# A change to a kernel

A Trainium2 kernel in Tile. Each change is traced through the code before it is run; then its result is given, and at the end why.

## The inputs

From the reference program:

~~~python
D_MODEL = 1024
BATCH = 1
SEQ = 256
DEPTH = 1
PLE_DIM = 256
N_DIFF_HEADS = 8
DIFF_HEAD_DIM = 64
DIFF_V_DIM = 2 * DIFF_HEAD_DIM
N_RET_HEADS = 4
RET_KEY_DIM = 128
RET_VAL_DIM = 2 * RET_KEY_DIM
D_FF = 4 * D_MODEL
Q_BLOCK = 128
RET_CHUNK = 128
EPS = 1e-6
DIFF_QK_W = N_DIFF_HEADS * 2 * DIFF_HEAD_DIM
DIFF_V_W = N_DIFF_HEADS * DIFF_V_DIM
RET_QK_W = N_RET_HEADS * RET_KEY_DIM
RET_V_W = N_RET_HEADS * RET_VAL_DIM
IN_SPLITS = (DIFF_QK_W, DIFF_QK_W, DIFF_V_W,
             RET_QK_W, RET_QK_W, RET_V_W, RET_V_W,
             D_MODEL, D_MODEL)
D_IN = sum(IN_SPLITS)
N_MIXERS = 2
MLSTM_HEADS = 4
MLSTM_DQK = D_MODEL // (2 * MLSTM_HEADS)
MLSTM_DV = D_MODEL // MLSTM_HEADS
MLSTM_QK = MLSTM_HEADS * MLSTM_DQK
MLSTM_V = MLSTM_HEADS * MLSTM_DV
MLSTM_IN = 2 * MLSTM_QK + 2 * MLSTM_V + 2 * MLSTM_HEADS
CHUNK = 64
SCONV_WIDTH = D_MODEL
CONV_K = 3
D_FF_2 = 2816
_drawn_inputs = setup_inputs
def setup_inputs(seed=0):
    out = dict(first_inputs(seed))
    for name, value in second_inputs(seed + 1).items():
        if name != "x":
            out[name + "_2"] = value
    return out
def setup_inputs(seed=0):
    import zlib
    import numpy as np
    out = dict(_drawn_inputs(seed))
    spreads = {}
    factors = {'lam_k1': 3.012,
     'lam_q2': 3.145,
     'g_diff_sub': 4.529,
     'g_ple': 29.309,
     'l0_mlstm_head_norm_2': 5.396,
     'l0_norm_ffn_2': 4.13,
     'l0_ffn_conv_b_2': 4.197,
     'final_norm_2': 8.725,
     'g_ret_sub': 6.646}
    for name, (base, spread) in spreads.items():
        noise = np.random.default_rng([zlib.crc32(name.encode()), seed]).standard_normal(out[name].shape)
        drawn = base * np.exp(spread * noise) if base else spread * noise
        out[name] = __import__('jax').numpy.asarray(drawn.astype(out[name].dtype))
    for name, factor in factors.items():
        out[name] = (out[name] * factor).astype(out[name].dtype)
    return out
~~~

## The kernel

This version passes the check below. Parts that the changes do not touch are left out, as marked.

~~~python
import math
from contextlib import ExitStack
import numpy as np
import concourse.bass as bass
import concourse.tile as tile
from concourse import mybir
from concourse._compat import with_exitstack
F32 = mybir.dt.float32
F32R = mybir.dt.float32r
ACTF = mybir.ActivationFunctionType
ALU = mybir.AluOpType
AXX = mybir.AxisListType.X
P = 128
T = 256
D = 1024
EPS = 1e-6
LAM_INIT = 0.8 - 0.6 * math.exp(-0.3 * 0)
LNEXP = "natural_log_exp_and_others"
NBUF = 6
NRAW = 5
NWARM = 9
NRAWUP = 2
JOINT = (("q0", "k0"), ("wo0", "wo1"), ("f1_0", "f1_1"), ("pg0", "pg1"), ("mq0", "mk0"), ("mw0", "mw1"), ("ug0", "uv0"))
NUP = 2816 // 256
NPAR = 65 + 176 + 2
GAINS = [
# ... lines 27 to 32 left out
    def slab(name, w, k0, nk, cl):
        index[name] = len(slabs)
        slabs.append((name, w, k0, nk, cl))
# ... lines 36 to 87 left out
def block_kernel(ctx: ExitStack, tc: tile.TileContext, I, out):
    nc = tc.nc
    V, S, G, TE = nc.vector, nc.scalar, nc.gpsimd, nc.tensor
    const = ctx.enter_context(tc.tile_pool(name="const", bufs=1))
    wpool = ctx.enter_context(tc.tile_pool(name="w", bufs=3))
    big = ctx.enter_context(tc.tile_pool(name="big", bufs=11))
    work = ctx.enter_context(tc.tile_pool(name="work", bufs=2))
    psum = ctx.enter_context(tc.tile_pool(name="psum", bufs=4, space=bass.MemoryType.PSUM))
    def bigt(name, dt=F32, cols=2048):
        return big.tile([P, 2056], dt, tag="big", name=name)[:, 0:cols]
    def c8(t):
        return t.rearrange("p (c t) -> p c t", t=T)
    def mmbank(name):
        return psum.tile([P, 512], F32, tag="mm", name=name)
    def aux(name):
        return psum.tile([P, 512], F32, tag="aux", name=name)
    def wk(name, cols, tag=None, bufs=2, parts=P):
        return work.tile([parts, cols], F32, tag=tag or name, name=name, bufs=bufs)
    def b2(ap):
        return ap.unsqueeze(1).to_broadcast([P, 2, T])
    def pr(ap):
        return ap.rearrange("p (c t) -> p c t", c=2)
    slabs, index, order = _plan()
    NS = len(slabs)
# ... lines 112 to 116 left out
    def geometry(i):
        name, w, k0, nk, cl = slabs[i]
        return nk // 2, 64 if name == "mg" else 2048 // nk
    def dma_to(n):
        while state["dma"] < min(n, len(order)):
            i, s = order[state["dma"]]
            name, w, k0, nk, cl = slabs[i]
            kk, cw = geometry(i)
            raw = wpool.tile([P, 1024], F32, tag="raw", name=f"raw_{name}_{s}", bufs=NRAW)
            v = raw[:, 0:kk * cw].rearrange("p (k n) -> p k n", k=kk)
            nc.sync.dma_start(out=raw[:, 0:kk * cw], in_=I["w"][state["dma"], :, 0:kk * cw])
            raw_t[i, s] = v
            state["dma"] += 1
    def high_to(n):
        while state["high"] < min(n, len(order)):
            i, s = order[state["high"]]
            kk, cw = geometry(i)
            dma_to(state["high"] + 1)
            hi = wpool.tile([P, 1024], F32R, tag="hi", name=f"hi_{slabs[i][0]}_{s}", bufs=NBUF)
            hi_t[i, s] = hi[:, 0:kk * cw].rearrange("p (k n) -> p k n", k=kk)
            S.activation(hi_t[i, s], raw_t[i, s], ACTF.Copy)
            state["high"] += 1
    def split_to(n):
        while state["split"] < min(n, len(order)):
            i, s = order[state["split"]]
            kk, cw = geometry(i)
            high_to(state["split"] + 1)
            raw = raw_t.pop((i, s))
            lo = wpool.tile([P, 1024], F32R, tag="lo", name=f"lo_{slabs[i][0]}_{s}", bufs=NBUF)
            lo_t[i, s] = lo[:, 0:kk * cw].rearrange("p (k n) -> p k n", k=kk)
            V.tensor_tensor(out=lo_t[i, s], in0=raw, in1=hi_t[i, s].bitcast(F32), op=ALU.subtract)
            state["split"] += 1
            dma_to(state["split"] + NRAW)
    def advance(gen):
        try:
            next(gen)
            return True
        except StopIteration:
            return False
    def slot():
        high_to(state["done"] + NBUF)
        pending[:] = [(i, g) for i, g in pending if advance(g)]
        split_to(state["done"] + NBUF)
        while state["done"] < len(order) and order[state["done"]] in used:
            state["done"] += 1
    STAT = 10 ** 6
    def drain(upto=None):
        while True:
            now = [(i, g) for i, g in pending if upto is None or i <= upto]
            if not now:
                return
            for e in now:
                if not advance(e[1]):
                    pending.remove(e)
    def later(i, f):
        def gen():
            r = f()
            if r is not None:
                yield from r
        pending.append((i, gen()))
    def need(i, s):
        split_to(order.index((i, s)) + 1)
    def pe_b(ps, i, xh, xl, ks, m, start, stop):
        kk, cw = geometry(i)
        mc = min(P, cw)
        o = ps[0:mc, m * T:(m + 1) * T]
        for k in ks:
            hv, lv = hi_t[i, k // kk], lo_t[i, k // kk]
            a, x = k % kk, k
            sl = slice(m * P, m * P + mc)
            st, sp = start and k == ks[0], stop and k == ks[-1]
            TE.matmul(o, lhsT=hv[:, a, sl], rhs=xh[:, x, :], start=st, stop=False, skip_group_check=True)
            TE.matmul(o, lhsT=hv[:, a, sl], rhs=xl[:, x, :], start=False, stop=False, skip_group_check=True)
            TE.matmul(o, lhsT=lv[:, a, sl], rhs=xh[:, x, :], start=False, stop=sp, skip_group_check=True)
    def pe_a(ps, i, xh, xl, ks, t, start, stop):
        o = ps[:, t * T:(t + 1) * T]
        ts = slice(t * P, (t + 1) * P)
        for k in ks:
            hv, lv = hi_t[i, k // 4], lo_t[i, k // 4]
            a = k % 4
            st, sp = start and k == ks[0], stop and k == ks[-1]
            TE.matmul(o, lhsT=xh[:, k, ts], rhs=hv[:, a, :], start=st, stop=False, skip_group_check=True)
            TE.matmul(o, lhsT=xl[:, k, ts], rhs=hv[:, a, :], start=False, stop=False, skip_group_check=True)
            TE.matmul(o, lhsT=xh[:, k, ts], rhs=lv[:, a, :], start=False, stop=sp, skip_group_check=True)
    hooks_pe, hooks_post, hooks_mid = {}, {}, {}
    def at(name, pe=None, post=None, off=0, mid=False):
        i = index[name] + off
        if mid:
            hooks_mid.setdefault(i, []).append((pe, post))
            return
        if pe:
            hooks_pe.setdefault(i, []).append(pe)
        if post:
            hooks_post.setdefault(i, []).append(post)
    def after(i, *posts):
        if i in hooks_pe:
            drain(i - 1)
            for f in hooks_pe.pop(i):
                f()
        slot()
        for f in list(posts) + hooks_post.pop(i, []):
            later(i, f)
# ... lines 219 to 232 left out
    def step_b(name, xh, xl, post):
        i = index[name]
        ps = (aux if name == "mg" else mmbank)(f"ps_{name}")
        nm = 1 if name == "mg" else 2
        def piece(s):
            for m in range(nm):
                pe_b(ps, i, xh, xl, range(4 * s, 4 * s + 4), m, s == 0 and m == 0, s == 1 and m == nm - 1)
        halves(i, piece)
        after(i, lambda: post(ps))
    def step_a(name, xh, xl, post):
        i = index[name]
        ps = mmbank(f"ps_{name}")
        def piece(s):
            for t in range(2):
                pe_a(ps, i, xh, xl, range(4 * s, 4 * s + 4), t, s == 0 and t == 0, s == 1 and t == 1)
        halves(i, piece)
        after(i, lambda: post(ps))
    def joint(names, xh, xl, stat_pe, stat_post, posts, early=None, wait=1):
        idx = [index[n] for n in names]
        pss = [mmbank(f"ps_{n}") for n in names]
        def stat():
            drain()
            stat_pe()
            stat_post()
        def tail():
            if early is None:
                stat()
            for i, ps, post in zip(idx, pss, posts):
                later(i, lambda ps=ps, post=post: post(ps))
            for i in idx:
                for f in hooks_post.pop(i, []):
                    later(i, f)
        for ks in (range(0, 4), range(4, 6), range(6, 8)):
            for i, ps in zip(idx, pss):
                need(i, ks[0] // 4)
                for m in range(2):
                    pe_b(ps, i, xh, xl, ks, m, ks[0] == 0 and m == 0, ks[0] == 6 and m == 1)
                if ks[0] != 4:
                    used.add((i, ks[0] // 4))
                if i == idx[1] and ks[0] == early:
                    stat()
                if ks[0] != 6 or i == idx[0]:
                    slot()
        for i in idx:
            if i in hooks_pe:
                for f in hooks_pe.pop(i):
                    f()
        if wait:
            slot()
            tails.append((idx[1] + wait, tail))
        else:
            slot()
            tail()
    with tc.manual_schedule():
# ... lines 287 to 289 left out
        par = const.tile([P, NPAR], F32, name="par")
        nc.scalar.dma_start(out=par[:, 0:8], in_=I["par"][:, 0:8])
        first = [wpool.tile([P, 1024], F32, tag="raw", name=f"raw_{n}", bufs=NRAW) for n in range(4)]
# ... lines 293 to 300 left out
        ones = const.tile([P, P], F32, name="ones")
        V.memset(ones, 1.0 / D)
        epst = const.tile([P, 1], F32, name="epst")
        V.memset(epst, EPS)
        warm = aux("warm")
        for _ in range(NWARM):
            TE.matmul(warm[:, 0:P], lhsT=ones, rhs=ones, start=True, stop=True)
        ident = const.tile([P, P], F32, name="ident")
        nc.gpsimd.dma_start(out=ident, in_=I["c_ident"])
        lamt = wk("lamt", 768, tag="lg")[:, 0:T].rearrange("p (j d) -> p j d", j=4)
        cD = bigt("cD")
        maskT = const.tile([P, 384], F32, name="maskT")
        def newton(v, y0, w, name, out_t=None, parts=P, eps=EPS):
            t = wk(f"nt_{name}", w, tag=f"nt{w}", parts=parts, bufs=1)
            V.tensor_tensor(out=t, in0=y0, in1=y0, op=ALU.mult)
            V.scalar_tensor_tensor(out=t, in0=v, scalar=eps, in1=t, op0=ALU.add, op1=ALU.mult)
            V.tensor_scalar(out=t, in0=t, scalar1=-0.5, scalar2=1.5, op0=ALU.mult, op1=ALU.add)
            r = out_t if out_t is not None else wk(f"nr_{name}", w, tag=f"nr{w}", parts=parts, bufs=1 if w == T else 2)
            V.tensor_tensor(out=r, in0=t, in1=y0, op=ALU.mult)
            return r
        def rs_act(v, w, name, parts=P):
            y0 = wk(f"y0_{name}", w, tag=f"y0{w}", parts=parts)
            S.activation(y0, v, ACTF.Ln, bias=epst[0:parts, :])
            S.activation(y0, y0, ACTF.Exp, scale=-0.5)
            return y0
        hh, hl = bigt("hh", F32R), bigt("hl", F32R)
        hhv, hlv = c8(hh), c8(hl)
        goff = _offsets()
        def gcol(n, c=0):
            return par[:, goff[n] + c:goff[n] + c + 1]
        sqt = {}
        def sq_new(key):
            sqt[key] = wk(f"sqa_{key}", 512, tag="sqb" if key == "n5" else "sqa", bufs=1)
        def sq_add(key, src, j, scale=None):
            dst = sqt[key] if j == 0 else wk(f"sq_{key}_{j}", 512, tag="sq512", bufs=2)
            if scale is None:
                S.activation(dst, src, ACTF.Square)
            else:
                for c in range(2):
                    S.activation(dst[:, c * T:(c + 1) * T], src[:, c, :], ACTF.Square, scale=scale(2 * j + c))
            if j:
                V.tensor_tensor(out=sqt[key], in0=sqt[key], in1=dst, op=ALU.add)
            if j == 3:
                s = wk(f"sqs_{key}", T, tag="ssb" if key == "n5" else "ssa", bufs=1)
                V.tensor_tensor(out=s, in0=sqt[key][:, 0:T], in1=sqt[key][:, T:512], op=ALU.add)
                sqt[key] = s
        def split_gain(src, hv, lv, j, g, cs=(0, 1)):
            for c in cs:
                S.activation(hv[:, 2 * j + c, :], src[:, c, :], ACTF.Copy, scale=g(2 * j + c))
            for c in cs:
                V.scalar_tensor_tensor(out=lv[:, 2 * j + c, :], in0=src[:, c, :], scalar=g(2 * j + c),
                                       in1=hv[:, 2 * j + c, :].bitcast(F32), op0=ALU.mult, op1=ALU.subtract)
        def split_plain(src, hv, lv):
            S.activation(hv, src, ACTF.Copy)
            yield
            V.tensor_tensor(out=lv, in0=src, in1=hv.bitcast(F32), op=ALU.subtract)
        r1 = wk("r1", T, bufs=1)
        r1q = wk("r1q", T, bufs=1)
        r1c = wk("r1c", 2, bufs=1)
        lam = wk("lam", 1, bufs=1)
        def x_split(j, cs=(0, 1)):
            split_gain(xT[:, 2 * j:2 * j + 2, :], hhv, hlv, j, lambda c: gcol("g_mix", c), cs)
        sq_new("n1")
        for n in range(4):
            for tag, dt, d in (("hi", F32R, hi_t), ("lo", F32R, lo_t)):
                t = wpool.tile([P, 1024], dt, tag=tag, name=f"{tag}_{n}", bufs=NBUF)
                d[order[n]] = t.rearrange("p (k n) -> p k n", k=4)
        def first_split(n, ks):
            rv, hv, lv = first[n].rearrange("p (k n) -> p k n", k=4)[:, ks, :], hi_t[order[n]][:, ks, :], lo_t[order[n]][:, ks, :]
            S.activation(hv, rv, ACTF.Copy)
            V.tensor_tensor(out=lv, in0=rv, in1=hv.bitcast(F32), op=ALU.subtract)
        for k in range(2):
            x_split(0, (k,))
            first_split(0, slice(k, k + 1))
        first_split(1, slice(0, 2))
        for c in range(1, 4):
            x_split(c)
            sq_add("n1", x[:, (c - 1) * 512:c * 512], c - 1)
            for n in (c // 2 * 2, c // 2 * 2 + 1):
                first_split(n, slice(c % 2 * 2, c % 2 * 2 + 2))
        sq_add("n1", x[:, 1536:2048], 3)
        state["high"] = state["split"] = 4
        split_to(6)
        store = {}
        def r1_pe():
            pv = aux("pv_n1")
            TE.matmul(pv[:, 0:T], lhsT=ones, rhs=sqt["n1"], start=True, stop=True)
            store["pv1"] = pv
        def r1_post():
            pv = store.pop("pv1")
            y0 = rs_act(pv[:, 0:T], T, "n1")
            newton(pv[:, 0:T], y0, T, "n1", r1)
            V.tensor_scalar(out=r1q, in0=r1, scalar1=0.125, scalar2=None, op0=ALU.mult)
        def col_pe(key, r):
            def f():
                pc = aux(f"pc_{key}")
                for t in range(2):
                    TE.transpose(pc[:, t * P:(t + 1) * P], r[:, t * P:(t + 1) * P], ident)
                store[key] = pc
            return f
        def col_post(key, rc):
            def f():
                pc = store.pop(key)
                V.tensor_copy(rc, pc[:, 0:T].rearrange("p (t n) -> p t n", n=P)[:, :, 0])
            return f
        qt, kt = {}, {}
        def post_q(j):
            def f(ps):
                qt[j] = wk(f"qt{j}", 512, tag="qt", bufs=2)
                V.tensor_tensor(out=pr(qt[j]), in0=pr(ps), in1=b2(r1q), op=ALU.mult)
            return f
        def post_k(j):
            def f(ps):
                kt[j] = wk(f"kt{j}", 512, tag="kt", bufs=3)
                V.tensor_tensor(out=pr(kt[j]), in0=pr(ps), in1=b2(r1), op=ALU.mult)
            return f
        def post_tok(dst, j, rc):
            def f(ps):
                for t in range(2):
                    S.activation(dst[:, t, j * T:(j + 1) * T], ps[:, t * T:(t + 1) * T], ACTF.Copy, scale=rc[:, t:t + 1])
            return f
        def post_tok_split(dh, dl, j, rc, o):
            def f(ps):
                for t in range(2):
                    S.activation(dh[:, t, o:o + T], ps[:, t * T:(t + 1) * T], ACTF.Copy, scale=rc[:, t:t + 1])
                yield
                for t in range(2):
                    V.scalar_tensor_tensor(out=dl[:, t, o:o + T], in0=ps[:, t * T:(t + 1) * T], scalar=rc[:, t:t + 1],
                                           in1=dh[:, t, o:o + T].bitcast(F32), op0=ALU.mult, op1=ALU.subtract)
            return f
        def weighed(ps, w, name):
            s_ = wk(f"w_{name}", 384, tag="a")
            V.tensor_tensor(out=s_, in0=ps[:, 0:384], in1=w, op=ALU.mult)
            sp = work.tile([P, 768], F32R, tag="lg", name=f"ws_{name}", bufs=2)
            S.activation(sp[:, 0:384], s_, ACTF.Copy)
            V.tensor_tensor(out=sp[:, 384:768], in0=s_, in1=sp[:, 0:384].bitcast(F32), op=ALU.subtract)
            return sp
        def mix(o, sp, blocks):
            for q, (c, vh, vl) in enumerate(blocks):
                h_, l_ = sp[:, c:c + P], sp[:, 384 + c:384 + c + P]
                TE.matmul(o, lhsT=h_, rhs=vh, start=q == 0, stop=False)
                TE.matmul(o, lhsT=l_, rhs=vh, start=False, stop=False)
                TE.matmul(o, lhsT=h_, rhs=vl, start=False, stop=q == len(blocks) - 1)
        def post_scaled(dst, j, r):
            def f(ps):
                V.tensor_tensor(out=dst[:, 2 * j:2 * j + 2, :], in0=pr(ps), in1=b2(r), op=ALU.mult)
            return f
        def lam_calc():
            pl = wk("pl", T, tag="nt256", bufs=1)[:, 0:64]
            sl_ = wk("sl", 2, bufs=1)
            for j in range(2):
                V.tensor_tensor(out=pl, in0=lamt[:, 2 * j, :], in1=lamt[:, 2 * j + 1, :], op=ALU.mult)
                V.tensor_reduce(out=sl_[:, j:j + 1], in_=pl, op=ALU.add, axis=AXX)
            S.activation(sl_, sl_, ACTF.Exp)
            V.tensor_tensor(out=lam, in0=sl_[:, 0:1], in1=sl_[:, 1:2], op=ALU.subtract)
            V.tensor_scalar(out=lam, in0=lam, scalar1=LAM_INIT, scalar2=None, op0=ALU.add)
            gd = wk("gd", 1, bufs=1)
            V.tensor_scalar(out=gd, in0=gcol("g_diff_sub"), scalar1=1.0 - LAM_INIT, scalar2=None, op0=ALU.mult)
            store["gd"] = gd
        va = bigt("va").rearrange("p (t n) -> p t n", t=2)
        yah, yal = bigt("yah", F32R), bigt("yal", F32R)
        yahv, yalv = c8(yah), c8(yal)
        def attention(h, base):
            st = {}
            slope = 2.0 ** (-8.0 * (h + 1) / 8)
            def s0_pe():
                q, k = qt[h // 2], kt[h // 2]
                c0 = (h % 2) * T
                st["sc"] = [aux(f"sc{h}_{c}") for c in range(2)]
                for o, n, qo in ((0, T, P), (T, P, 0)):
                    for c in range(2):
                        r = slice(64 * c, 64 * c + 64)
                        TE.matmul(st["sc"][c][:, o:o + n], lhsT=q[r, c0 + qo:c0 + qo + P], rhs=k[r, c0:c0 + n],
                                  start=True, stop=True)
            def s0_post():
                lg = wk(f"lg{h}", 768, tag="lg", bufs=2).rearrange("p (c n) -> p c n", c=2)
                for c in range(2):
                    V.scalar_tensor_tensor(out=lg[:, c, :], in0=cD[:, 0:384], scalar=slope, in1=st["sc"][c][:, 0:384],
                                           op0=ALU.mult, op1=ALU.add)
                nm = wk(f"nm{h}", 4, tag="nm")
                V.tensor_reduce(out=nm[:, 0:2], in_=lg[:, :, 0:T], op=ALU.max, axis=AXX, negate=True)
                V.tensor_reduce(out=nm[:, 2:4], in_=lg[:, :, T:384], op=ALU.max, axis=AXX, negate=True)
                del st["sc"]
                yield
                sm = wk(f"sm{h}", 4, tag="sm")
                for b, sl in ((0, slice(0, T)), (2, slice(T, 384))):
                    for c in range(2):
                        S.activation(lg[:, c, sl], lg[:, c, sl], ACTF.Exp, bias=nm[:, b + c:b + c + 1],
                                     accum_out=sm[:, b + c:b + c + 1])
                st["lg"], st["sm"] = lg, sm
            def s0b_post():
                lg, sm = st.pop("lg"), st.pop("sm")
                V.reciprocal(out=sm, in_=sm)
                V.tensor_scalar(out=sm[:, 1:4:2], in0=sm[:, 1:4:2], scalar1=lam, scalar2=None, op0=ALU.mult)
                a = wk(f"a{h}", 384, tag="a")
                for b, sl in ((0, slice(0, T)), (2, slice(T, 384))):
                    V.tensor_scalar(out=lg[:, 1, sl], in0=lg[:, 1, sl], scalar1=sm[:, b + 1:b + 2], scalar2=None, op0=ALU.mult)
                    V.scalar_tensor_tensor(out=a[:, sl], in0=lg[:, 0, sl], scalar=sm[:, b:b + 1], in1=lg[:, 1, sl],
                                           op0=ALU.mult, op1=ALU.subtract)
                st["a"] = a
            def s1_pe():
                a = st.pop("a")
                pa = aux(f"pa{h}")
                TE.transpose(pa[:, 0:P], a[:, T:384], ident)
                TE.transpose(pa[:, P:T], a[:, 0:P], ident)
                TE.transpose(pa[:, T:384], a[:, P:T], ident)
                st["pa"] = pa
            def s1_post():
                at_ = wk(f"aT{h}", 384, tag="aT")
                S.copy(at_, st.pop("pa")[:, 0:384])
                st["aT"] = at_
            def s2_pe():
                at_ = st.pop("aT")
                py = aux(f"py{h}")
                hs = slice(h * P, (h + 1) * P)
                TE.matmul(py[:, 0:P], lhsT=at_[:, 0:P], rhs=va[:, 0, hs], start=True, stop=True)
                TE.matmul(py[:, P:T], lhsT=at_[:, P:T], rhs=va[:, 0, hs], start=True, stop=False)
                TE.matmul(py[:, P:T], lhsT=at_[:, T:384], rhs=va[:, 1, hs], start=False, stop=True)
                st["py"] = py
            def s2_post():
                py = st.pop("py")
                y = wk(f"ya{h}", T, tag="ya")
                S.copy(y, py[:, 0:T])
                ss = wk(f"ass{h}", 2, tag="ss2")
                jk = wk(f"ysq{h}", T, tag="ysq")
                for t in range(2):
                    ts = slice(t * P, (t + 1) * P)
                    S.activation(jk[:, ts], py[:, ts], ACTF.Square, scale=P ** -0.5, accum_out=ss[:, t:t + 1])
                y0 = rs_act(ss, 2, f"a{h}")
                yield
                rs = newton(ss, y0, 2, f"a{h}")
                for t in range(2):
                    ts = slice(t * P, (t + 1) * P)
                    V.tensor_scalar(out=y[:, ts], in0=y[:, ts], scalar1=rs[:, t:t + 1], scalar2=None, op0=ALU.mult)
                st["y"] = y
            def s3_pe():
                y = st.pop("y")
                pt = aux(f"pyt{h}")
                for t in range(2):
                    ts = slice(t * P, (t + 1) * P)
                    TE.transpose(pt[:, ts], y[:, ts], ident)
                st["pt"] = pt
            def s3_post():
                pt = st.pop("pt")
                S.activation(yahv[:, h, :], pt[:, 0:T], ACTF.Copy, scale=store["gd"])
                yield
                V.scalar_tensor_tensor(out=yalv[:, h, :], in0=pt[:, 0:T], scalar=store["gd"],
                                       in1=yahv[:, h, :].bitcast(F32), op0=ALU.mult, op1=ALU.subtract)
            at("q0", s0_pe, s0_post, base)
            at("q0", None, s0b_post, base + 1)
            at("q0", s1_pe, s1_post, base + 2)
            at("q0", s2_pe, s2_post, base + 3)
            at("q0", s3_pe, s3_post, base + 5)
        for h, base in enumerate((3, 5, 8, 10, 12, 14, 16, 17)):
            attention(h, base)
        def retention(h, base):
            st = {}
            def r0_pe():
                ps = aux(f"rs{h}")
                TE.matmul(ps[:, 0:T], lhsT=krt[:, h, 0:P], rhs=qrt[:, h, :], start=True, stop=True)
                TE.matmul(ps[:, T:384], lhsT=krt[:, h, P:T], rhs=qrt[:, h, P:T], start=True, stop=True)
                st["ps"] = ps
            def r0_post():
                st["s"] = weighed(st.pop("ps"), cD[:, 384 * (h + 1):384 * (h + 2)], f"r{h}")
            def r1_pe_():
                s_ = st.pop("s")
                py = aux(f"ry{h}")
                hs = slice(h * T, (h + 1) * T)
                mix(py[:, 0:T], s_, [(0, vrh[:, 0, hs], vrl[:, 0, hs])])
                mix(py[:, T:512], s_, [(P, vrh[:, 0, hs], vrl[:, 0, hs]), (T, vrh[:, 1, hs], vrl[:, 1, hs])])
                st["py"] = py
            def r1_post_():
                py = pr(st.pop("py"))
                ss = wk(f"rss{h}", 2, tag="ss2")
                jk = wk(f"rsq{h}", T, tag="ysq")
                S.copy(yn[:, :, h * T:(h + 1) * T], py)
                for t in range(2):
                    S.activation(jk, py[:, t, :], ACTF.Square, scale=T ** -0.5, accum_out=ss[:, t:t + 1])
                y0 = rs_act(ss, 2, f"r{h}")
                yield
                newton(ss, y0, 2, f"r{h}", rsr[:, 2 * h:2 * h + 2])
# ... lines 582 to 594 left out
        def r1_tail():
            drain()
            r1_pe()
            r1_post()
            for j, post in enumerate((post_q(0), post_k(0))):
                later(i, lambda j=j, post=post: post(ps0[j]))
# ... lines 601 to 604 left out
        def r1c_tail():
            col_pe("c1", r1)()
            later(i, col_post("c1", r1c))
            later(i, lambda: post_tok(va, 0, r1c)(store.pop("va0")))
# ... lines 609 to 628 left out
        def silu_gr():
            for t in range(2):
                S.activation(gr[:, t, :], gr[:, t, :], ACTF.Silu)
        def gate_tok(y, j, c, gate):
            hs = slice(j * T, (j + 1) * T)
            for t in range(2):
                V.scalar_tensor_tensor(out=y[:, t, hs], in0=y[:, t, hs], scalar=c[:, 2 * j + t:2 * j + t + 1],
                                       in1=gate[:, t, hs], op0=ALU.mult, op1=ALU.mult)
        def turn_pe(y, j, key):
            pt = aux(f"tu_{key}{j}")
            for d in range(2):
                for t in range(2):
                    TE.transpose(pt[:, d * T + t * P:d * T + (t + 1) * P], y[:, t, j * T + d * P:j * T + (d + 1) * P], ident)
            store[f"tu_{key}{j}"] = pr(pt)
        def turn_post(hv, lv, j, key, g):
            split_gain(store.pop(f"tu_{key}{j}"), hv, lv, j, lambda c: gcol(g, c))
        def yr_alloc():
            store["yrh"], store["yrl"] = c8(bigt("yrh", F32R)), c8(bigt("yrl", F32R))
        def sig(dst, js):
            def f():
                for j in js:
                    S.activation(dst[:, 2 * j:2 * j + 2, :], dst[:, 2 * j:2 * j + 2, :], ACTF.Sigmoid)
            return f
# ... lines 652 to 673 left out
        def post_wd(j):
            def f(ps):
                mx[j] = wk(f"mx{j}", 768, tag="lg")[:, 0:512]
                V.tensor_tensor(out=pr(mx[j]), in0=pr(ps), in1=ga[:, 2 * j:2 * j + 2, :], op=ALU.mult)
            return f
        def post_wr(j):
            def f(ps):
                t = gb[:, 2 * j:2 * j + 2, :]
                V.tensor_tensor(out=t, in0=pr(ps), in1=t, op=ALU.mult)
                m = pr(mx.pop(j))
                V.tensor_tensor(out=m, in0=m, in1=t, op=ALU.add)
                yield
                yield from split_plain(m, mhv[:, 2 * j:2 * j + 2, :], mlv[:, 2 * j:2 * j + 2, :])
            return f
# ... lines 688 to 692 left out
        def nop():
            return None
        def post_res(key, j, hv, lv, g, r=None):
            def f(ps):
                xp = xT[:, 2 * j:2 * j + 2, :]
                if r is None:
                    V.tensor_tensor(out=xp, in0=pr(ps), in1=xp, op=ALU.add)
                else:
                    t = wk(f"pr_{key}{j}", 768, tag="lg")[:, 0:512]
                    V.tensor_tensor(out=pr(t), in0=pr(ps), in1=b2(r), op=ALU.mult)
                    V.tensor_tensor(out=xp, in0=xp, in1=pr(t), op=ALU.add)
                yield
                split_gain(xp, hv, lv, j, lambda c: gcol(g, c))
                later(STAT, lambda: sq_add(key, xp, j))
# ... lines 707 to 713 left out
        def r2_pe_():
            pv = aux("pv_n2")
            TE.matmul(pv[:, 0:T], lhsT=ones, rhs=sqt["n2"], start=True, stop=True)
            store["pv2"] = pv
        def r2_post_():
            pv = store.pop("pv2")
            y0 = wk("y0_n2", T, tag="y0256")
            S.activation(y0, pv[:, 0:T], ACTF.Ln, bias=epst)
            S.activation(y0, y0, ACTF.Exp, scale=-1.0)
            V.scalar_tensor_tensor(out=r2, in0=pv[:, 0:T], scalar=EPS, in1=y0, op0=ALU.add, op1=ALU.mult)
            V.tensor_scalar(out=r2, in0=r2, scalar1=-1.0, scalar2=2.0, op0=ALU.mult, op1=ALU.add)
            V.tensor_tensor(out=r2, in0=r2, in1=y0, op=ALU.mult)
# ... lines 726 to 745 left out
        pTh, pTl = (pr(work.tile([P, 512], F32R, tag="kt", name=n, bufs=3)) for n in ("pTh", "pTl"))
# ... lines 747 to 754 left out
                def piece(s):
                    for m in range(2):
                        pe_b(ps, i, ah[kg], al[kg], range(4 * s, 4 * s + 4), m, kg == 0 and s == 0 and m == 0,
                             kg == 3 and s == 1 and m == 1)
# ... lines 759 to 765 left out
        for j in range(4):
            ps = mmbank(f"ps_wp{j}")
            for m in range(2):
                o = ps[:, m * T:(m + 1) * T]
                sl = slice((2 * j + m) * P, (2 * j + m + 1) * P)
                for k in range(2):
                    hv, lv = hi_t[i, k], lo_t[i, k]
                    TE.matmul(o, lhsT=hv[:, 0, sl], rhs=pTh[:, k, :], start=k == 0, stop=False)
                    TE.matmul(o, lhsT=hv[:, 0, sl], rhs=pTl[:, k, :], start=False, stop=False)
                    TE.matmul(o, lhsT=lv[:, 0, sl], rhs=pTh[:, k, :], start=False, stop=k == 1)
            later(i, lambda j=j, ps=ps: S.copy(pw[:, 2 * j:2 * j + 2, :], pr(ps)) and None)
            if j == 1:
# ... lines 778 to 781 left out
        def r3_pe():
            pv = aux("pv_n3")
            TE.matmul(pv[:, 0:T], lhsT=ones, rhs=sqt["n3"], start=True, stop=True)
            store["pv3"] = pv
        def r3_post():
            pv = store.pop("pv3")
            y0 = rs_act(pv[:, 0:T], T, "n3")
            newton(pv[:, 0:T], y0, T, "n3", r3)
        gfg = wk("gfg", 8, bufs=1)
        go, gn = goff["g_final"], goff["l0_norm_mix_2"]
        V.tensor_tensor(out=gfg, in0=par[:, go:go + 8], in1=par[:, gn:gn + 8], op=ALU.mult)
        h4h, h4l = c8(bigt("h4h", F32R)), c8(bigt("h4l", F32R))
        sq_new("n4")
        sq_new("n5")
        def post_pg(j):
            def f(ps):
                g = pr(wk(f"pgs{j}", 768, tag="lg")[:, 0:512])
                V.tensor_tensor(out=g, in0=pr(ps), in1=b2(r3), op=ALU.mult)
                yield
                S.activation(g, g, ACTF.Sigmoid)
                if j == 3:
                    S.preload_act_table_set(LNEXP)
                yield
                V.tensor_tensor(out=g, in0=g, in1=pw[:, 2 * j:2 * j + 2, :], op=ALU.mult)
                xp = xT[:, 2 * j:2 * j + 2, :]
                V.tensor_tensor(out=xp, in0=xp, in1=g, op=ALU.add)
                yield
                split_gain(xp, h4h, h4l, j, lambda c: gfg[:, c:c + 1])
                later(STAT, lambda: sq_add("n4", xp, j))
                later(STAT, lambda: sq_add("n5", xp, j, scale=lambda c: gcol("g_final", c)))
            return f
        drain(STAT - 1)
        joint(["pg0", "pg1"], h3h, h3l, r3_pe, r3_post, [post_pg(0), post_pg(1)], early=4, wait=0)
        for j in (2, 3):
            step_b(f"pg{j}", h3h, h3l, post_pg(j))
        r4 = wk("r4", T, tag="r1", bufs=1)
        rr = wk("rr", T, bufs=1)
        rrc = wk("rrc", 2, bufs=1)
        rrq = wk("rrq", T, tag="r1q", bufs=1)
        def r4_pe():
            pv = aux("pv_n4")
            TE.matmul(pv[:, 0:T], lhsT=ones, rhs=sqt["n4"], start=True, stop=True)
            TE.matmul(pv[:, T:512], lhsT=ones, rhs=sqt["n5"], start=True, stop=True)
            store["pv4"] = pv
        def r4_post():
            pv = store.pop("pv4")
            m4 = wk("m4", T, tag="ysq")
            V.tensor_copy(m4, pv[:, 0:T])
            v = wk("v5", T, tag="ysq")
            V.tensor_scalar(out=v, in0=m4, scalar1=EPS, scalar2=EPS, op0=ALU.add, op1=ALU.mult)
            V.tensor_tensor(out=v, in0=pv[:, T:512], in1=v, op=ALU.add)
            y0 = wk("y0_n5", T, tag="y0256")
            S.activation(y0, v, ACTF.Ln)
            S.activation(y0, y0, ACTF.Exp, scale=-0.5)
            newton(v, y0, T, "n5", rr, eps=0.0)
            V.tensor_scalar(out=rrq, in0=rr, scalar1=128.0 ** -0.5, scalar2=None, op0=ALU.mult)
            store["m4"] = m4
        def r4_late():
            m4 = store.pop("m4")
            y0 = rs_act(m4, T, "n4")
            yield
            newton(m4, y0, T, "n4", r4)
        gt = {}
        def post_mg(ps):
            gi = wk("gi", 384, tag="aT")[0:4, 0:T]
            gf = wk("gf", 384, tag="aT")[0:4, 0:T]
            V.tensor_tensor(out=gi, in0=ps[0:4, 0:T], in1=rr[0:4, :], op=ALU.mult)
            V.tensor_tensor(out=gf, in0=ps[32:36, 0:T], in1=rr[32:36, :], op=ALU.mult)
            V.tensor_scalar(out=gi, in0=gi, scalar1=par[0:4, goff["gates"]:goff["gates"] + 1], scalar2=None, op0=ALU.add)
            V.tensor_scalar(out=gf, in0=gf, scalar1=par[0:4, goff["gates"] + 1:goff["gates"] + 2], scalar2=None, op0=ALU.add)
            l = wk("gl", 512, tag="qt")[0:4, 0:T]
            yield
            S.activation(l, gf, ACTF.Abs)
            S.activation(l, l, ACTF.Exp, scale=-1.0)
            S.activation(l, l, ACTF.Ln, bias=1.0)
            gt["gi"], gt["gf"], gt["l"] = gi, gf, l
        def gates2():
            gi, gf, l = gt.pop("gi"), gt.pop("gf"), gt.pop("l")
            V.scalar_tensor_tensor(out=l, in0=gf, scalar=0.0, in1=l, op0=ALU.min, op1=ALU.subtract)
            ones4 = wk("ones4", T, tag="ya")[0:4, :]
            V.memset(ones4, 1.0)
            bc = gf
            V.tensor_tensor_scan(out=bc, data0=ones4, data1=l, initial=0.0, op0=ALU.mult, op1=ALU.add)
            a = gi
            V.tensor_tensor(out=a, in0=gi, in1=bc, op=ALU.subtract)
            me = wk("me", 512, tag="kt", bufs=3)[0:4, :]
            V.tensor_tensor_scan(out=me[:, 0:T], data0=a, data1=a, initial=0.0, op0=ALU.max, op1=ALU.max)
            V.scalar_tensor_tensor(out=l, in0=bc, scalar=-1.0, in1=me[:, 0:T], op0=ALU.mult, op1=ALU.subtract)
            S.activation(me[:, T:512], l, ACTF.Exp)
            mp = work.tile([P, 512], F32R, tag="qt", name="mp", bufs=2)[0:4, :]
            S.activation(mp[:, 0:T], me[:, 0:T], ACTF.Copy)
            V.tensor_tensor(out=mp[:, T:512], in0=me[:, 0:T], in1=mp[:, 0:T].bitcast(F32), op=ALU.subtract)
            gt["a"], gt["me"], gt["mp"] = a, me, mp
        def gates3_pe():
            pa = aux("pa_g")
            for t in range(2):
                for q, src in enumerate((gt["a"], gt["me"][:, T:512])):
                    TE.transpose(pa[:, 8 * q + 4 * t:8 * q + 4 * t + 4], src[:, t * P:(t + 1) * P], ident[0:4, 0:4])
            gt["pa"] = pa
        def gates3_post():
            ac = wk("acol", 16, bufs=1)
            V.tensor_copy(ac, gt.pop("pa")[:, 0:16])
            gt["ac"] = ac
        dm = bigt("dm").rearrange("p (h n) -> p h n", h=4)
        pick = const.tile([P, 512], F32R, name="pick")[0:4, :]
        S.activation(pick.rearrange("p (h n) -> p h n", h=4), ident[0:4, 0:4].unsqueeze(2).to_broadcast([4, 4, P]), ACTF.Copy)
        def decay_pe(j):
            pm = aux(f"mm{j}")
            for c in range(2):
                h = 2 * j + c
                sel = pick[:, h * P:(h + 1) * P]
                TE.matmul(pm[:, c * T:(c + 1) * T], lhsT=sel, rhs=gt["mp"][:, 0:T], start=True, stop=False)
                TE.matmul(pm[:, c * T:(c + 1) * T], lhsT=sel, rhs=gt["mp"][:, T:512], start=False, stop=True)
            gt[f"pm{j}"] = pm
        def decay_post(j):
            pm, ac = gt.pop(f"pm{j}"), gt["ac"]
            for c in range(2):
                h = 2 * j + c
                for o, n, q, a in ((0, T, 0, ac[:, h:h + 1]), (T, P, P, ac[:, 4 + h:5 + h])):
                    V.scalar_tensor_tensor(out=dm[:, h, o:o + n], in0=pm[:, c * T + q:c * T + q + n], scalar=a,
                                           in1=maskT[:, o:o + n], op0=ALU.subtract, op1=ALU.max)
            yield
            d = dm[:, 2 * j:2 * j + 2, 0:384]
            S.activation(d, d, ACTF.Exp, scale=-1.0)
        mqk = bigt("mqk")
        mqt, mkt = c8(mqk)[:, 0:4, :], c8(mqk)[:, 4:8, :]
        mvh, mvl = (bigt(n, F32R, cols=2056).rearrange("p (t n) -> p t n", t=2) for n in ("mvh", "mvl"))
        for c in range(2):
            cs = slice(514 * c + T, 514 * c + T + 2)
            S.activation(mvh[:, :, cs], ident[:, 0:4].rearrange("p (t n) -> p t n", t=2), ACTF.Copy, scale=0.0, bias=1.0)
            S.activation(mvl[:, :, cs], ident[:, 0:4].rearrange("p (t n) -> p t n", t=2), ACTF.Copy, scale=0.0)
        hn = bigt("hn").rearrange("p (t n) -> p t n", t=2)
        mc = wk("mc", 8, bufs=1)
        def mlstm(h, n0, n1):
            st = {}
            va_, dc = ((0, T), (2, 0))[h % 2]
            def h0_pe():
                ps = aux(f"ms{h}")
                TE.matmul(ps[:, 0:T], lhsT=mkt[:, h, 0:P], rhs=mqt[:, h, :], start=True, stop=True)
                TE.matmul(ps[:, T:384], lhsT=mkt[:, h, P:T], rhs=mqt[:, h, P:T], start=True, stop=True)
                st["ps"] = ps
            def h0_post():
                if h == 0:
                    yield
                st["d"] = weighed(st.pop("ps"), dm[:, h, 0:384], f"m{h}")
            def h1_pe():
                d = st.pop("d")
                vs = slice(514 * (h // 2) + T * (h % 2), 514 * (h // 2) + T * (h % 2) + 258)
                py = [aux(f"my{h}_{t}") for t in range(2)]
                mix(py[0][:, 0:258], d, [(0, mvh[:, 0, vs], mvl[:, 0, vs])])
                mix(py[1][:, 0:258], d, [(P, mvh[:, 0, vs], mvl[:, 0, vs]), (T, mvh[:, 1, vs], mvl[:, 1, vs])])
                st["py"] = py
            def h1_post():
                py, ac = st.pop("py"), gt["ac"]
                ss = wk(f"mss{h}", 2, tag="ss2")
                q = wk(f"mq{h}", 2, tag="q2")
                jk = wk(f"msq{h}", T, tag="ysq")
                for t in range(2):
                    v = py[t][:, va_:va_ + T]
                    S.copy(hn[:, t, h * T:(h + 1) * T], v)
                    S.activation(jk, v, ACTF.Square, scale=T ** -0.5, accum_out=ss[:, t:t + 1])
                    S.activation(q[:, t:t + 1], py[t][:, dc:dc + 1], ACTF.Abs)
                yield
                eb = ac[:, 8:16].rearrange("p (t h) -> p t h", h=4)[:, :, h]
                V.tensor_tensor(out=q, in0=q, in1=eb, op=ALU.max)
                V.reciprocal(out=q, in_=q)
                v = wk(f"mvv{h}", 2, tag="v2")
                V.tensor_tensor(out=v, in0=q, in1=q, op=ALU.mult)
                V.tensor_tensor(out=v, in0=ss, in1=v, op=ALU.mult)
                y0 = rs_act(v, 2, f"m{h}")
                yield
                rs = newton(v, y0, 2, f"m{h}")
                V.tensor_tensor(out=mc[:, 2 * h:2 * h + 2], in0=q, in1=rs, op=ALU.mult)
            at(n0, h0_pe, h0_post)
            at(n1, h1_pe, h1_post)
        def xnorm():
            for c in range(8):
                V.scalar_tensor_tensor(out=xT[:, c, :], in0=xT[:, c, :], scalar=gcol("g_final", c), in1=r4,
                                       op0=ALU.mult, op1=ALU.mult)
        at("mk1", col_pe("c5", rr))
        at("mk1", col_post("c5", rrc))
        at("mq1", None, gates2)
        at("mv0", gates3_pe, gates3_post)
        at("mo0", None, r4_late)
        for j, n in enumerate(("mv1", "mv1")):
            at(n, lambda j=j: decay_pe(j), lambda j=j: decay_post(j))
        mlstm(0, "mv1", "mv3")
        mlstm(2, "mv3", "mo0")
        mlstm(3, "mv3", "mo0")
        mlstm(1, "mv2", "mv3")
        at("mo1", None, xnorm)
        drain(STAT - 1)
        joint(["mq0", "mk0"], h4h, h4l, r4_pe, r4_post, [post_scaled(mqt, 0, rrq), post_scaled(mkt, 0, rr)])
        step_b("mg", h4h, h4l, post_mg)
        step_b("mq1", h4h, h4l, post_scaled(mqt, 1, rrq))
        step_b("mk1", h4h, h4l, post_scaled(mkt, 1, rr))
        for j in range(4):
            step_a(f"mv{j}", h4h, h4l, post_tok_split(mvh, mvl, j, rrc, 514 * (j // 2) + 258 * (j % 2)))
        og = bigt("og").rearrange("p (t n) -> p t n", t=2)
        hsh, hsl = c8(bigt("hsh", F32R)), c8(bigt("hsl", F32R))
        def post_mo(j):
            def f(ps):
                for t in range(2):
                    S.activation(og[:, t, j * T:(j + 1) * T], ps[:, t * T:(t + 1) * T], ACTF.Copy if j < 2 else ACTF.Sigmoid,
                                 scale=rrc[:, t:t + 1])
                if j == 3:
                    S.preload_act_table_set(LNEXP)
            return f
        def og01():
            for t in range(2):
                S.activation(og[:, t, 0:512], og[:, t, 0:512], ACTF.Sigmoid)
        at("mo1", None, og01)
        for j, n in ((0, "mo1"), (1, "mo1"), (2, "mo2")):
            at(n, None, lambda j=j: gate_tok(hn, j, mc, og))
            at("mo3", lambda j=j: turn_pe(hn, j, "m"), lambda j=j: turn_post(hsh, hsl, j, "m", "l0_mlstm_head_norm_2"), mid=j < 2)
        at("mo3", None, lambda: gate_tok(hn, 3, mc, og))
        for j in range(4):
            step_a(f"mo{j}", h4h, h4l, post_mo(j))
        h6h, h6l = c8(bigt("h6h", F32R)), c8(bigt("h6l", F32R))
        sq_new("n6")
        drain(STAT - 1)
        joint(["mw0", "mw1"], hsh, hsl, lambda: turn_pe(hn, 3, "m"), lambda: turn_post(hsh, hsl, 3, "m", "l0_mlstm_head_norm_2"), [post_res("n6", j, h6h, h6l, "l0_norm_ffn_2") for j in (0, 1)],
              early=0)
        for j in (2, 3):
            step_b(f"mw{j}", hsh, hsl, post_res("n6", j, h6h, h6l, "l0_norm_ffn_2"))
        r6 = wk("r6", T, tag="r1", bufs=1)
        def r6_pe():
            pv = aux("pv_n6")
            TE.matmul(pv[:, 0:T], lhsT=ones, rhs=sqt["n6"], start=True, stop=True)
            store["pv6"] = pv
        cvt = par[:, goff["conv"]:goff["conv"] + 176]
        def r6_post():
            pv = store.pop("pv6")
            y0 = rs_act(pv[:, 0:T], T, "n6")
            newton(pv[:, 0:T], y0, T, "n6", r6)
            for j in range(4):
                later(0, lambda j=j: h7_split(j))
        gh, gl = {}, {}
        h7h, h7l = c8(bigt("h7h", F32R)), c8(bigt("h7l", F32R))
        def h7_split(j):
            for _ in range(j):
                yield
            s2 = slice(2 * j, 2 * j + 2)
            t = pr(wk(f"h7_{j}", 768, tag="lg")[:, 0:512])
            for c in range(2):
                V.scalar_tensor_tensor(out=t[:, c, :], in0=xT[:, 2 * j + c, :], scalar=gcol("l0_norm_ffn_2", 2 * j + c), in1=r6,
                                       op0=ALU.mult, op1=ALU.mult)
            yield
            yield from split_plain(t, h7h[:, s2, :], h7l[:, s2, :])
        ug, uv = {}, {}
        ring = bigt("ring").rearrange("p (r n) -> p r n", r=4)
        def conv(ps, c0, s, name):
            y = pr(ring[:, s % 4, :])
            u = pr(ps)
            if s < 2 * NRAWUP:
                u = pr(wk(f"u_{name}", 512, tag="qt"))
                V.tensor_tensor(out=u, in0=pr(ps), in1=b2(r6), op=ALU.mult)
                yield
            for c in range(2):
                cc = c0 + c
                S.activation(y[:, c, :], u[:, c, :], ACTF.Identity, scale=cvt[:, 88 + cc:89 + cc], bias=cvt[:, 132 + cc:133 + cc])
            yield
            for c in range(2):
                cc = c0 + c
                V.scalar_tensor_tensor(out=y[:, c, 1:T], in0=u[:, c, 0:T - 1], scalar=cvt[:, 44 + cc:45 + cc], in1=y[:, c, 1:T],
                                       op0=ALU.mult, op1=ALU.add)
                V.scalar_tensor_tensor(out=y[:, c, 2:T], in0=u[:, c, 0:T - 2], scalar=cvt[:, cc:cc + 1], in1=y[:, c, 2:T],
                                       op0=ALU.mult, op1=ALU.add)
            yield
        def post_ug(j):
            def f(ps):
                yield from conv(ps, 2 * j, 2 * j, f"g{j}")
                y = ug[j] = pr(ring[:, (2 * j) % 4, :])
                S.activation(y, y, ACTF.Silu)
                if j == NUP - 1:
                    S.preload_act_table_set(LNEXP)
            return f
        def post_uv(j):
            def f(ps):
                yield from conv(ps, 22 + 2 * j, 2 * j + 1, f"v{j}")
                y = pr(ring[:, (2 * j + 1) % 4, :])
                V.tensor_tensor(out=y, in0=ug.pop(j), in1=y, op=ALU.mult)
                yield
                b, r = divmod(2 * j, 8)
                if r == 0:
                    gh[b], gl[b] = c8(bigt(f"gh{b}", F32R)), c8(bigt(f"gl{b}", F32R))
                yield from split_plain(y, gh[b][:, r:r + 2, :], gl[b][:, r:r + 2, :])
            return f
        xtok = bigt("xtok").rearrange("p (t d) -> p t d", t=2)
        def xtok_pe(t, n):
            def f():
                pt = aux(f"xt{t}{n}")
                for c in range(4):
                    TE.transpose(pt[:, c * P:(c + 1) * P], xT[:, 4 * n + c, t * P:(t + 1) * P], ident)
                store[f"xt{t}{n}"] = pt
            return f
        def xtok_post(t, n):
            def f():
                S.copy(xtok[:, t, n * 512:(n + 1) * 512], store.pop(f"xt{t}{n}"))
            return f
        for q in range(4):
            at(f"uv{q + 2}", xtok_pe(q // 2, q % 2), xtok_post(q // 2, q % 2))
        drain(STAT - 1)
        joint(["ug0", "uv0"], h6h, h6l, r6_pe, r6_post, [post_ug(0), post_uv(0)], early=4, wait=0)
        for j in range(1, NUP):
            if j == NRAWUP:
                drain(0)
            hv, lv = (h6h, h6l) if j < NRAWUP else (h7h, h7l)
            step_b(f"ug{j}", hv, lv, post_ug(j))
            step_b(f"uv{j}", hv, lv, post_uv(j))
        gfb = bigt("gfb")[:, 0:D]
        nc.gpsimd.dma_start(out=gfb, in_=I["final_norm_2"].partition_broadcast(P))
        cuts = {0: ((0, 512), (512, 1024)), 1: ((0, 512), (512, 768), (768, 1024))}
        acc = {(t, c): (mmbank if c[0] == 768 else aux)(f"acc{t}_{c[0]}") for t in range(2) for c in cuts[t]}
        NK = 22
        LATE = 4
        def pe_down(i, s, t, c):
            hv, lv = hi_t[i, s], lo_t[i, s]
            k = 2 * (i - index["dn0"]) + s
            b, r = divmod(k, 8)
            ts = slice(t * P, (t + 1) * P)
            ns = slice(*c)
            o = acc[t, c][:, 0:c[1] - c[0]]
            TE.matmul(o, lhsT=gh[b][:, r, ts], rhs=hv[:, 0, ns], start=k == 0, stop=False)
            TE.matmul(o, lhsT=gl[b][:, r, ts], rhs=hv[:, 0, ns], start=False, stop=False)
            TE.matmul(o, lhsT=gh[b][:, r, ts], rhs=lv[:, 0, ns], start=False, stop=k == NK - 1)
# ... lines 1108 to 1123 left out
        def summed(t, q):
            c0, c1 = cuts[t][q]
            xs = xtok[:, t, c0:c1]
            V.tensor_tensor(out=xs, in0=acc[t, (c0, c1)][:, 0:c1 - c0], in1=xs, op=ALU.add)
            jk = wk(f"fj{t}{q}", 512, tag="sq512", bufs=2)
            S.activation(jk[:, 0:c1 - c0], xs, ACTF.Square, scale=1.0 / 32.0, accum_out=fs[:, 3 * t + q:3 * t + q + 1])
        def total(t, q):
            f = fs[:, 3 * t + q:3 * t + q + 1]
            V.scalar_tensor_tensor(out=f, in0=fs[:, 3 * t + q - 1:3 * t + q], scalar=EPS if q == 1 else 0.0, in1=f,
                                   op0=ALU.add, op1=ALU.add)
            return f
        def gained(t, n):
            xs = xtok[:, t, n * 512:(n + 1) * 512]
            V.tensor_tensor(out=xs, in0=xs, in1=gfb[:, n * 512:(n + 1) * 512], op=ALU.mult)
        def rough(v, t):
            y0 = wk(f"fy{t}", 1)
            S.activation(y0, v, ACTF.Ln)
            S.activation(y0, y0, ACTF.Exp, scale=-0.5)
            return y0
        def refined(v, y0, t):
            r = wk(f"fr{t}", 1)
            V.tensor_scalar(out=r, in0=y0, scalar1=y0, scalar2=v, op0=ALU.mult, op1=ALU.mult)
            V.tensor_scalar(out=r, in0=r, scalar1=-0.5, scalar2=1.5, op0=ALU.mult, op1=ALU.add)
            V.tensor_tensor(out=r, in0=r, in1=y0, op=ALU.mult)
            return r
        def scaled_act(t, n, r):
            ns = slice(n * 512, (n + 1) * 512)
            S.activation(xtok[:, t, ns], xtok[:, t, ns], ACTF.Copy, scale=r)
            nc.sync.dma_start(out=out[0, t * P:(t + 1) * P, ns], in_=xtok[:, t, ns])
        def scaled_dve(t, n, r):
            ns = slice(n * 512, (n + 1) * 512)
            V.tensor_scalar(out=xtok[:, t, ns], in0=xtok[:, t, ns], scalar1=r, scalar2=None, op0=ALU.mult)
            nc.sync.dma_start(out=out[0, t * P:(t + 1) * P, ns], in_=xtok[:, t, ns])
# ... lines 1157 to 1191 left out
def _offsets():
    off, o = {}, 0
    for n, r in GAINS + [("conv", 176), ("gates", 2)]:
        off[n] = o
        o += r
    assert o == NPAR
    return off
def _columns(a):
    return np.asarray(a).reshape(-1, P).T
# ... lines 1201 to 1229 left out
def kernel(**inputs):
# ... lines 1231 to 1234 left out
    for name, a in (_packed(inputs) | _constants()).items():
        a = np.ascontiguousarray(a)
        arrays[f"in_{name}_dram"] = a
        args[name] = nc.dram_tensor(f"in_{name}_dram", a.shape, mybir.dt.from_np(a.dtype), kind="ExternalInput").ap()
    out = nc.dram_tensor("out_0_dram", (1, T, D), F32, kind="ExternalOutput").ap()
# ... lines 1240 to 1244 left out
~~~

## The check

Each version is built for the chip and then run in the instruction-level simulator with its race detector on. The run must end, and the outputs must be finite and agree with the reference within bounds. A version can fail by a data race, a semaphore race, a deadlock, NaN or inf, wrong values, a read of memory that it has not written, or a refusal by the build. The simulator fills memory that was never written with NaN and refuses most reads of bytes that still belong to an earlier tile. Tile gives a tile its slot at its first write; tiles of one tag take their slots in the order in which the code first writes them, while other ready work may be reordered; a deadlock over slots is found when the kernel is built.

## Change 1, to the kernel above

~~~diff
--- before.py
+++ after.py
@@ -432,12 +432,13 @@
             s_ = wk(f"w_{name}", 384, tag="a")
             V.tensor_tensor(out=s_, in0=ps[:, 0:384], in1=w, op=ALU.mult)
             sp = work.tile([P, 768], F32R, tag="lg", name=f"ws_{name}", bufs=2)
-            S.activation(sp[:, 0:384], s_, ACTF.Copy)
-            V.tensor_tensor(out=sp[:, 384:768], in0=s_, in1=sp[:, 0:384].bitcast(F32), op=ALU.subtract)
-            return sp
+            sh, sl = sp[:, 0:384], sp[:, 384:768]
+            S.activation(sh, s_, ACTF.Copy)
+            V.tensor_tensor(out=sl, in0=s_, in1=sh.bitcast(F32), op=ALU.subtract)
+            return sh, sl
         def mix(o, sp, blocks):
             for q, (c, vh, vl) in enumerate(blocks):
-                h_, l_ = sp[:, c:c + P], sp[:, 384 + c:384 + c + P]
+                h_, l_ = sp[0][:, c:c + P], sp[1][:, c:c + P]
                 TE.matmul(o, lhsT=h_, rhs=vh, start=q == 0, stop=False)
                 TE.matmul(o, lhsT=l_, rhs=vh, start=False, stop=False)
                 TE.matmul(o, lhsT=h_, rhs=vl, start=False, stop=q == len(blocks) - 1)
@@ -921,7 +922,7 @@
                 TE.matmul(ps[:, T:384], lhsT=mkt[:, h, P:T], rhs=mqt[:, h, P:T], start=True, stop=True)
                 st["ps"] = ps
             def h0_post():
-                if h == 0:
+                if h < 2:
                     yield
                 st["d"] = weighed(st.pop("ps"), dm[:, h, 0:384], f"m{h}")
             def h1_pe():
@@ -968,7 +969,7 @@
         mlstm(0, "mv1", "mv3")
         mlstm(2, "mv3", "mo0")
         mlstm(3, "mv3", "mo0")
-        mlstm(1, "mv2", "mv3")
+        mlstm(1, "mv1", "mv3")
         at("mo1", None, xnorm)
         drain(STAT - 1)
         joint(["mq0", "mk0"], h4h, h4l, r4_pe, r4_post, [post_scaled(mqt, 0, rrq), post_scaled(mkt, 0, rr)])
~~~

### Trace

1. The diff, hunk by hunk.
- Hunk 1a (`weighed`): the slices `sp[:, 0:384]` and `sp[:, 384:768]` get the names `sh`, `sl`; the function returns the pair. Pool tags "a" and "lg".
- Hunk 1b (`mix`): `h_`, `l_` are taken from `sp[0]`, `sp[1]`.
- Hunk 2 (`h0_post`): the leading `yield` now applies to heads 0 and 1. It touches `dm[:, h, 0:384]`, bank `ms{h}` (tag "aux", 4 slots), tags "a" and "lg".
- Hunk 3: head 1's first stage moves from slab "mv2" to "mv1"; `ms1` joins the PE hooks of mv1.

2. Hunk 1, addresses. `sp[1][:, c:c + P]` is columns 384+c to 384+c+128 of the tile, for c = 0, 128, 256: 384–512, 512–640, 640–768, as before. The callers `r0_post` and `h0_post` store the result in `st["s"]` and `st["d"]`, and only `mix` indexes it. Dtypes, engines and instructions are unchanged.

3. Hunks 2 and 3: is `dm[:, 1, :]` final when head 1 reads it? The registration order at mv1 is `decay(0)`, `decay(1)`, `mlstm(0)`, `mlstm(1)`. `after(mv1, post_tok_split)` drains, runs the PE hooks, calls `slot()`, then queues in order: G0 = `post_tok_split(1)`, G1 = `decay_post(0)`, G2 = `decay_post(1)`, G3 = `h0_post(0)`, G4 = `h0_post(1)`.
- First advance: G0 writes `dh`; G1 writes `dm` heads 0 and 1 (`op0=ALU.subtract, op1=ALU.max`) and yields; G2 does heads 2 and 3; G3 and G4 yield at once.
- Second advance: G0 writes `dl`; G1 runs `S.activation(d, d, ACTF.Exp, scale=-1.0)` on `dm[:, 0:2, 0:384]`; G2 on heads 2:4; G3 and G4 call `weighed`.
`slot` and `drain` both walk `pending` in list order, so the Exp of head 1 is traced before G4 reads it. The widened `if h < 2: yield` closes this.

4. Are `mkt[:, 1]` and `mqt[:, 1]` written before `h0_pe(1)` at mv1? `post_scaled(mqt, 0, rrq)` writes `dst[:, 0:2, :]`, heads 0 and 1 in one instruction, and `post_scaled(mkt, 0, rr)` likewise. `after` runs `drain(i - 1)` before the hooks, and these posts belong to mq0 and mk0, several slabs earlier. The instruction that feeds head 0 at mv1 therefore also feeds head 1.

5. Tag "aux", 4 slots: does a fourth tile fit at mv1? PE hook order: `mm0`, `mm1`, `ms0`, `ms1`. Earlier aux tiles are `pv_n4` (read in `r4_post`), `ps_mg` (read in `post_mg`), `pc_c5` (read by `col_post("c5", rrc)`, registered in the PE position at mk1) and `pa_g` (read in `gates3_post`, queued at mv0 and emitted by `drain(mv0)` at the latest). All their readers are traced before the mv1 hooks and none needs a later aux tile. The four new tiles take four slots, with none to spare. `mm0`, `mm1` are freed by the first advance; `ms0`, `ms1` by the multiply in `weighed`.

6. PSUM bits of `ms1`. Two matmuls, each `start=True, stop=True`, into columns 0:256 and 256:384 of its own bank. The Trainium skill, "PSUM — Partial Sum Buffer", states that a first matmul clears the written-bits of the bank and leaves the data. Nothing accumulates here, so columns 0:384 are all valid at the read `ps[:, 0:384]`.

7. Later aux traffic. mv2 now has no hooks. At mv3 the PE order follows registration: `h1_pe(0)` gives `my0_0`, `my0_1`; `h0_pe(2)` gives `ms2`; `h0_pe(3)` gives `ms3`; `h1_pe(1)` gives `my1_0`, `my1_1`. Six tiles ask for four slots, so the last two wait on TensorE for releases. `my0_*` are read by the ScalarE block of `h1_post(0)`, which needs only those banks and tags "ss2", "ysq", "q2", and is traced ahead of `h1_post(1)`. The slots come free without any later PE instruction. The first four need `mm0`, `mm1`, `ms0`, `ms1` released, all of whose readers are traced by `drain(mv2)` at the latest. No cycle on "aux".

8. The removed hook at mv2 took `drain(mv1)` with it. Does any mv2 or mv3 reader depend on that drain? mv2's post reads its own bank and `rrc`. `h1_pe(0)` and `h1_pe(1)` read `st["d"]` and `mvh[:, t, 0:258]`, `mvh[:, t, 256:514]`. Those come from the mv0 post (offset 0, columns 0:256), the constants at 256:258, and the mv1 post (offset 258, columns 258:514). mv3 still has PE hooks, so `drain(i - 1)` finishes every generator up to mv2 before they run. `halves` and the slab order in `_plan` are left out; the drain at mv3 holds whichever number of `slot()` calls lies between.

9. Tag "lg", 2 slots. Order of first writes: `ws_m0`, `ws_m1`, `ws_m2`, `ws_m3`, unchanged; only `ws_m1` comes one slab earlier. Earlier "lg" tiles are `pgs0`–`pgs3`, whose last read `xp + g` lies long before. `ws_m0` and `ws_m1` hold both slots until `mix` at mv3. `ws_m2` takes the slot `ws_m0` frees after `h1_pe(0)`. `ws_m3` needs `ws_m1` released by `h1_pe(1)`, which waits for aux slots freed by `h1_post(0)`'s ScalarE block. That block is traced before the ScalarE Copy into `ws_m2` and `ws_m3`, so the in-order queue does not block it.

10. Tag "a", 2 slots. `w_m0` and `w_m1` are now written in the same advance: two tiles, two slots, each released by its Copy and subtract. The earlier tiles `a{h}` and `w_r{h}` were consumed in the first layer.

11. Neighbours on each engine. VectorE in the second advance: `dl` writes reading an "mm" bank, then multiply and subtract for head 0, then for head 1. ScalarE: two Exp, two Copy. `ms1` is read by VectorE only, and all operands start at partition 0, so no quadrant mismatch arises. The read of `dm` after the ScalarE Exp is a tracked tile dependency. No tag, size or semaphore is added, so no space sum is needed.

12. Weighing. Hunk 1 addresses the same bytes. The moved stage finds its q and k written, four aux slots for four tiles, and unchanged write orders on "lg" and "a". The riskiest new access is `in1=w` on `dm[:, 1, 0:384]`, closed by `if h < 2: yield` together with G1 standing before G4 in `pending`. The next risk is the full aux tag at mv1, closed by `gates3_post` being emitted before the mv1 hooks, by `drain(i - 1)` at the latest. The version is expected to pass.

Verdict before the run: it passes the check (chance of passing: 88 in 100).

### Result

The version passed the check.

## Why change 1 passed

A near version produced NaN or inf:

~~~text
NonfiniteError: dt.float32@my1_0_6815_set+2:[[512, 128], [1, 256]]_acted has 32512 nonfinite elements, 99.21875%
~~~

From that version to this one:

~~~diff
--- before.py
+++ after.py
@@ -923,5 +923,5 @@
                 st["ps"] = ps
             def h0_post():
-                if h == 0:
+                if h < 2:
                     yield
                 st["d"] = weighed(st.pop("ps"), dm[:, h, 0:384], f"m{h}")
~~~

The exposed read is `in1=w` in `weighed`, on `dm[:, h, 0:384]` for head 1. `decay_post` fills `dm` in two parts: `op0=ALU.subtract, op1=ALU.max` against `maskT`, then, after its `yield`, `S.activation(d, d, ACTF.Exp, scale=-1.0)`. The deciding rule comes from the code: `slot` and `drain` advance each generator of `pending` one step in list order, and a read sees the last write traced before it. With `mlstm(1, "mv1", "mv3")`, `h0_post(1)` is queued at mv1 behind `decay_post(0)`, so `if h < 2: yield` puts its read in the second advance, after the Exp.

The near version keeps `if h == 0:`, so head 1 multiplies its scores by `dm` before the Exp, in the first advance. In the original kernel that line was safe because head 1 sat at mv2, where `drain(i - 1)` finished `decay_post` first.

The message names `my1_0`, offset 2, 256 columns: `py[t][:, va_:va_ + T]` with `va_` = 2 in `h1_post(1)`, after an activation, likely the Square. 32512 = 127 × 256 of 32768 elements, which fits 127 partitions. Likely large `maskT` entries overflow for every token with a masked key; its values are not printed. On a chip: not run.

The trace in hindsight. The forecast was right, and step 3 decided it by the real cause: the near version's message at `my1_0` matches the read that `if h < 2: yield` delays.

Step 7 is false in "needs only those banks and tags "ss2", "ysq", "q2"": the block also runs `S.copy(hn[:, t, h * T:(h + 1) * T], v)`, the first write of `hn`, which needs a slot of tag "big".

Steps 4, 8 and 9 rested on left-out lines (`_plan`, `halves`, the handling of `tails`). The build settles that four tiles at mv1 and six at mv3 close no cycle on "aux", nor on "lg" or "big".

To carry over. When a post hook moves to the slab whose generator produces its input in place in several steps, count the advances of both generators in `pending` order. The read must be traced after the producer's last step once the `drain` between the slabs no longer covers it.
